# A change to a kernel

A Trainium2 kernel in Tile. Each change is traced through the code before it is run; then its result is given, and at the end why.

## The inputs

From the reference program:

~~~python
D_MODEL = 1024
BATCH = 1
SEQ = 256
DEPTH = 2
CTX_LEN = 256
GRID_W = 64
D_FF = 2816
N_MOD = 9
ROPE_BASE = 10000.0
Q_BLOCK = 128
NEG_INF = -1e30
EPS = 1e-6
SUBLN_EPS = 1e-5
MLA_HEADS = 4
MLA_Q_RANK = 256
MLA_KV_RANK = 128
MLA_NOPE = 64
MLA_ROPE = 32
MLA_V = 64
MLA_SCALE = (MLA_NOPE + MLA_ROPE) ** -0.5
DIFF_HEADS = 4
DIFF_HEAD = 32
DIFF_V = 2 * DIFF_HEAD
DIFF_SCALE = DIFF_HEAD ** -0.5
NA_HEADS = 4
NA_HEAD = 64
NA_ROWS = 8
NA_COLS = 16
NA_SCALE = NA_HEAD ** -0.5
GQA_HEADS = 4
GQA_KV_HEADS = 2
GQA_HEAD = 64
WINDOW = 128
GQA_SCALE = GQA_HEAD ** -0.5
N_BRANCH = 4
BRANCH_W = 256
DIFF_QK_W = DIFF_HEADS * 2 * DIFF_HEAD
DIFF_V_W = DIFF_HEADS * DIFF_V
NA_W = NA_HEADS * NA_HEAD
GQA_Q_W = GQA_HEADS * GQA_HEAD
GQA_KV_W = GQA_KV_HEADS * GQA_HEAD
IN_SIZES = (MLA_Q_RANK, MLA_KV_RANK, MLA_ROPE,
            DIFF_QK_W, DIFF_QK_W, DIFF_V_W,
            NA_W, NA_W, NA_W,
            GQA_Q_W, GQA_KV_W, GQA_KV_W)
IN_COLS = 2464
~~~

The reference program's inputs, by name, type and shape:

~~~text
x: float32 [1, 256, 1024]
c: float32 [1, 1024]
ctx: float32 [1, 256, 1024]
c_ctx: float32 [1024]
w_ada: float32 [2, 1024, 9216]
b_ada: float32 [2, 9216]
norm_ffn1: float32 [2, 1024]
ffn1_w_gu: float32 [2, 1024, 5632]
ffn1_w_down: float32 [2, 2816, 1024]
norm_mix: float32 [2, 1024]
w_in: float32 [2, 1024, 2464]
mla_q_norm: float32 [2, 256]
mla_w_uq: float32 [2, 256, 384]
mla_kv_norm: float32 [2, 128]
mla_w_ukv: float32 [2, 128, 512]
diff_lam: float32 [2, 4, 32]
diff_subln: float32 [2, 64]
na_rpb: float32 [2, 4, 15, 31]
gqa_sink: float32 [2, 4]
w_branch: float32 [2, 4, 256, 1024]
w_gate: float32 [2, 4, 1024, 1024]
b_gate: float32 [2, 4, 1024]
w_out: float32 [2, 1024, 1024]
norm_ffn2: float32 [2, 1024]
ffn2_w_gu: float32 [2, 1024, 5632]
ffn2_w_down: float32 [2, 2816, 1024]
final_norm: float32 [1024]
~~~

## The kernel

This version passes the check below. Parts that the changes do not touch are left out, as marked.

~~~python
import math
from contextlib import ExitStack
import numpy as np
import concourse.bass as bass
import concourse.tile as tile
import concourse.bacc as bacc
from concourse import mybir
from concourse.masks import make_identity
F32 = mybir.dt.float32
F32R = mybir.dt.float32r
I32 = mybir.dt.int32
AF = mybir.ActivationFunctionType
ALU = mybir.AluOpType
AX = mybir.AxisListType
PSUM = bass.MemoryType.PSUM
P = 128
D = 1024
KD = D // P
S = 256
T = 512
FF = 2816
KF = FF // P
DEPTH = 2
NMOD = 9
EPS = 1e-6
SUB_EPS = 1e-5
NEG = -1e30
GRID_W = 64
# ... lines 29 to 40 stand in the diff
def body(nc, tc, es, a):
    pers = es.enter_context(tc.tile_pool(name="pers", bufs=1))
    wp = es.enter_context(tc.tile_pool(name="wp", bufs=5))
    up = es.enter_context(tc.tile_pool(name="up", bufs=8))
    tp = es.enter_context(tc.tile_pool(name="tp", bufs=2))
    psmm = es.enter_context(tc.tile_pool(name="psmm", bufs=4, space=PSUM))
    pss = es.enter_context(tc.tile_pool(name="pss", bufs=2, space=PSUM))
    pst = es.enter_context(tc.tile_pool(name="pst", bufs=1, space=PSUM))
    psa = es.enter_context(tc.tile_pool(name="psa", bufs=1, space=PSUM))
    ident = pers.tile([P, P], F32, name="ident")
    make_identity(nc, ident)
    ones = pers.tile([P, 1], F32, name="ones")
    nc.vector.memset(ones, 1.0)
    blk = pers.tile([P, 2], F32, name="blk")
    nc.vector.memset(blk, 0.0)
    nc.vector.memset(blk[0:64, 0:1], 1.0)
    nc.vector.memset(blk[64:128, 1:2], 1.0)
    par = pers.tile([P, PAR_N], F32, name="par")
    nc.sync.dma_start(par, a["par"])
    def part(name):
        o, shape = PAR[name]
        n = int(np.prod(shape))
        v = par[:, o:o + n]
        if len(shape) == 1:
            return v
        names = "abcd"[:len(shape)]
        return v.rearrange(f"p ({' '.join(names)}) -> p {' '.join(names)}", **{c: d for c, d in zip(names, shape)})
    cpart, gains, gfin, bada, bgate, qng, kvg, subg, sink = [part(n) for n in PAR]
    h = []
    for k in range(KD):
        t = pers.tile([P, T], F32, name=f"h{k}")
# ... lines 72 to 78 stand in the diff
    rev = con[:, 6 * S:6 * S + P]
    sel = con[:, 6 * S + P:6 * S + P + 2]
    nsink = pers.tile([P, DEPTH, 4], F32, name="nsink")
    nc.vector.tensor_scalar(nsink, sink, -1.0, None, op0=ALU.mult)
    dlam = tp.tile([P, DEPTH, 4, 32], F32, name="dlam", tag="nt", bufs=3)
    nc.scalar.dma_start(dlam, a["dlam"])
    nlam = pers.tile([P, DEPTH], F32, name="nlam")
    for l in range(DEPTH):
        lam_init = 0.8 - 0.6 * math.exp(-0.3 * l)
        pr = tp.tile([P, 2, 32], F32, name="pr", tag="small64")
        d2 = dlam[:, l].rearrange("p (a b) d -> p a b d", b=2)
        nc.vector.tensor_mul(pr, d2[:, :, 0, :], d2[:, :, 1, :])
        sm = tp.tile([P, 2], F32, name="sm", tag="sm2")
        nc.vector.tensor_reduce(sm, pr, axis=AX.X, op=ALU.add)
# ... lines 93 to 96 left out
        nc.vector.tensor_scalar(nlam[:, l:l + 1], dd, -lam_init, None, op0=ALU.add)
    subl = pers.tile([P, DEPTH], F32, name="subl")
    for l in range(DEPTH):
        nc.vector.tensor_scalar(subl[:, l:l + 1], subg[:, l:l + 1], 1.0 - (0.8 - 0.6 * math.exp(-0.3 * l)), None, op0=ALU.mult)
    def weights(src, shape):
        n = shape[1] * shape[2]
        raw = wp.tile([P, 1024], F32, name="wraw", tag="wraw", bufs=3)
        rv = raw[:, :n].rearrange("p (k c) -> p k c", k=shape[1])
        nc.sync.dma_start(rv, src)
        hi = wp.tile([P, 1024], F32R, name="whi", tag="whi")
        lo = wp.tile([P, 1024], F32R, name="wlo", tag="wlo")
        nc.scalar.copy(hi[:, :n], raw[:, :n])
        nc.vector.tensor_sub(lo[:, :n], raw[:, :n], hi[:, :n])
        return (hi[:, :n].rearrange("p (k c) -> p k c", k=shape[1]),
                lo[:, :n].rearrange("p (k c) -> p k c", k=shape[1]))
    def mm3(ps, lw, rw, start, stop):
        (lh, ll), (rh, rl) = lw, rw
        nc.tensor.matmul(ps, lh, rh, start=start, stop=False)
        nc.tensor.matmul(ps, lh, rl, start=False, stop=False)
        nc.tensor.matmul(ps, ll, rh, start=False, stop=stop)
    def rsqrt_cols(ps, n, inv, eps):
        v = tp.tile([P, 8], F32, name="rv", tag="rv")
        nc.vector.tensor_scalar(v[:, :n], ps, inv, eps, op0=ALU.mult, op1=ALU.add)
        y = tp.tile([P, 8], F32, name="ry", tag="ry")
        q = tp.tile([P, 8], F32, name="rq", tag="rq")
        nc.vector.tensor_scalar(y[:, :n].bitcast(I32), v[:, :n].bitcast(I32), -0.5, 1597463007.0, op0=ALU.mult, op1=ALU.add)
        for _ in range(3):
            nc.vector.tensor_mul(q[:, :n], y[:, :n], y[:, :n])
# ... lines 125 to 143 stand in the diff
            self.n = {hv: 0 for hv in halves}
        def add(self, k, hv):
            if hv not in self.acc:
                return
            acc = self.acc[hv]
            src = h[k][:, hv[0]:hv[1]]
            if self.n[hv] == 0:
                nc.scalar.activation(acc, src, AF.Square)
            else:
                sq = tp.tile([P, S], F32, name="sq", tag="nt", bufs=3)
                nc.scalar.activation(sq, src, AF.Square)
                nc.vector.tensor_add(acc, acc, sq)
            self.n[hv] += 1
    def new_u():
# ... lines 158 to 206 stand in the diff
        m = mods[(l, i)]
        w = pool.tile([P, D], F32, name="wa", tag="wa", bufs=2)
        nc.sync.dma_start(w, a["wada"][(l * NMOD + i - 2) * KD + t])
        for v in range(2):
            junk = pool.tile([P, D], F32, name="junk", tag="junk", bufs=1)
            nc.vector.scalar_tensor_tensor(junk, w, 1.0, sbc[:, v], op0=ALU.mult, op1=ALU.mult, accum_out=m[:, t, v:v + 1])
    def ada_end(l, i):
        m = mods[(l, i)]
        nc.vector.tensor_add(m, m, bada[:, l, i].unsqueeze(2).to_broadcast([P, KD, 2]))
        if i in (1, 4, 7):
            g = gains[:, {1: 0, 4: 2, 7: 4}[i] + l].unsqueeze(2).to_broadcast([P, KD, 2])
            nc.vector.scalar_tensor_tensor(m, m, 1.0, g, op0=ALU.add, op1=ALU.mult)
        if i in (2, 8):
            nc.vector.tensor_scalar(m, m, 0.5, None, op0=ALU.mult)
    def ada_jobs(l, ids):
        return [(l, i, t) for i in ids for t in range(KD)]
# ... lines 223 to 233 stand in the diff
                    ada_end(l, i)
    def residual(k, ps, hv, off, gate):
        v = 0 if hv == LAT else 1
# ... lines 237 to 243 stand in the diff
            nc.scalar.activation(sg[:, :ntok], pg[:, :ntok], AF.Silu)
            af = fp.tile([P, T], F32, name="af", tag="af", bufs=3)
            nc.vector.tensor_mul(af[:, :ntok], sg[:, :ntok], pu[:, :ntok])
            ah = fp.tile([P, T], F32R, name="ah", tag="ah", bufs=10)
            al = fp.tile([P, T], F32R, name="al", tag="al", bufs=10)
            nc.scalar.copy(ah[:, :ntok], af[:, :ntok])
            nc.vector.tensor_sub(al[:, :ntok], af[:, :ntok], ah[:, :ntok])
# ... lines 251 to 256 stand in the diff
            j = j0
# ... lines 258 to 264 stand in the diff
                    act.append(activate(group[2 * e][1], group[2 * e + 1][1]))
                    jobs.run(2)
                j = 2
            for j in range(j, j1):
                g = pair(j)
                for w_, p_ in g:
                    for k in range(KD):
                        mm3(p_[:, :ntok], wk(w_, k), uk(u, k, 0, ntok), k == 0, k == KD - 1)
                act.append(activate(g[0][1], g[1][1]))
                jobs.run(2)
            nk = j1 - j0
            last = c == len(FF_CHUNKS) - 1
            skew = SKEW if last and len(halves) > 1 else 0
            def down(m, w_, lo, hi):
                ps = psmm.tile([P, 512], F32, name="pd", tag="mm")
                for k in range(nk):
                    mm3(ps[:, :hi - lo], wk(w_, k), (act[k][0][:, lo:hi], act[k][1][:, lo:hi]), k == 0, k == nk - 1)
                return ps
            for m in range(KD - skew):
                ps = down(m, weights(a[wd][l, m, :, j0:j1, :], [P, nk, P]), 0, ntok)
                for hv in halves:
                    residual(m, ps, hv, hv[0], gate)
                    if last:
                        nstats.add(m, hv)
                jobs.run(1)
            if last:
                tail = []
                for m in range(KD - skew, KD):
                    def f(hv, m=m, w_=weights(a[wd][l, m, :, j0:j1, :], [P, nk, P])):
                        residual(m, down(m, w_, *hv), hv, 0, gate)
                        nstats.add(m, hv)
                    tail.append(f)
                finish_phase(tail, nstats, halves, nxt)
# ... lines 298 to 304 stand in the diff
        def tile_(name, tag, bufs, dt=F32):
            return mp.tile([P, T], dt, name=name, tag=tag, bufs=bufs)
        def xt(name="x"):
            return tile_(name, "x", NX)
        def qk(name, dt=F32R):
            return tile_(name, "qk", NQK, dt)
        def mm_psum(name):
            return psmm.tile([P, 512], F32, name=name, tag="mm")
        def proj(tile_id, ntok):
            w_ = weights(a["win"][l, tile_id], [P, KD, P])
            ps = mm_psum("pj")
            for k in range(KD):
                mm3(ps[:, :ntok], wk(w_, k), uk(u, k, 0, ntok), k == 0, k == KD - 1)
            return ps
        def rotate(dst, src, which, rows=(0, P)):
            r0, r1 = rows
            tab = 0 if which == 32 else 2
            sh = tp.tile([P, S], F32, name="sh", tag="nt", bufs=3)
            nc.vector.stream_shuffle(sh[r0:r1], src[r0:r1, :S], SH32 if which == 32 else SH64)
            nc.vector.tensor_mul(sh[r0:r1], sh[r0:r1], rope[r0:r1, tab + 1])
            nc.vector.tensor_mul(dst[r0:r1, :S], src[r0:r1, :S], rope[r0:r1, tab])
            nc.vector.tensor_add(dst[r0:r1, :S], dst[r0:r1, :S], sh[r0:r1])
        def evac(ps, ntok, scale=None, which=0):
# ... lines 328 to 335 left out
        def vtok(src_list, width):
            pv = [mm_psum("pv") for _ in range(4)]
            k0 = 0
            for src, nk in src_list:
                w_ = weights(src, [P, nk, width])
                for kk in range(nk):
                    k = k0 + kk
                    for t in range(4):
                        mm3(pv[t][:, :width], uk(u, k, t * P, (t + 1) * P), wk(w_, kk), k == 0, k == KD - 1)
                k0 += nk
            return pv
# ... lines 347 to 350 left out
        def gate_part(i, part):
            sg = mp.tile([P, 2, T], F32, name="sig", tag="sig", bufs=2)
            for e in range(2):
                m = part * 2 + e
                w_ = weights(a["wgate"][l, i, m], [P, KD, P])
                ps = mm_psum("pgt")
                for k in range(KD):
                    mm3(ps[:, :nq], wk(w_, k), uk(u, k, 0, nq), k == 0, k == KD - 1)
                nc.vector.tensor_scalar(sg[:, e, :nq], ps[:, :nq], bgate[:, l, i, m:m + 1], None, op0=ALU.add)
            nc.scalar.activation(sg[:, :, :nq], sg[:, :, :nq], AF.Sigmoid)
            sigs[(i, part)] = sg
        def merge_part(i, part):
            y, sg = ys[i], sigs.pop((i, part))
            if part % 2 == 0:
                wbs[i] = weights(a["wbr"][l, i, part // 2], [P, 2, 512])
            wb = wbs[i]
            for e in range(2):
                m = part * 2 + e
                ps = mm_psum("pbr")
                c0 = (m % 4) * P
                for k in range(2):
                    mm3(ps[:, :nq], (wb[0][:, k, c0:c0 + P], wb[1][:, k, c0:c0 + P]), (y[k][0][:, :nq], y[k][1][:, :nq]), k == 0, k == 1)
                if i == 0:
                    nc.vector.tensor_mul(merged[:, m, :nq], ps[:, :nq], sg[:, e, :nq])
                else:
                    nc.vector.tensor_mul(sg[:, e, :nq], ps[:, :nq], sg[:, e, :nq])
# ... lines 377 to 404 stand in the diff
            wq = weights(a["wuq"][l], [P, 2, 384])
            for hd in range(4):
                if hd % 2 == 0:
                    pk = mm_psum("pk")
                    mm3(pk, (wkv[0][:, 0, hd * 64:hd * 64 + P], wkv[1][:, 0, hd * 64:hd * 64 + P]), ckn, True, True)
                kt_ = qk("mk", F32)
                r0 = (hd % 2) * 64
                nc.vector.tensor_copy(kt_[0:64], pk[r0:r0 + 64])
                nc.scalar.copy(kt_[64:96], kr[64:96])
                pq = mm_psum("pq")
                for k in range(2):
                    mm3(pq[:96, :nq], (wq[0][:, k, hd * 96:(hd + 1) * 96], wq[1][:, k, hd * 96:(hd + 1) * 96]), (cqn[k][0][:, :nq], cqn[k][1][:, :nq]), k == 0, k == 1)
                qt_ = qk("mq", F32)
                nc.scalar.activation(qt_[:96, :nq], pq[:96, :nq], AF.Copy, scale=MLA_SCALE)
                rotate(qt_, qt_, 32, (64, 96))
                Q["A", hd], K["A", hd] = [qt_[:96]], [kt_[:96]]
# ... lines 421 to 427 left out
        def diff_proj(p, is_q):
            ntok = nq if is_q else T
            x = evac(proj((DQ if is_q else DK) + p, ntok), ntok, DIFF_SCALE if is_q else None, 32)
            xh, xl = tile_("xh", "xs", 4, F32R), tile_("xl", "xs", 4, F32R)
            nc.scalar.copy(xh[:, :ntok], x[:, :ntok])
            nc.vector.tensor_sub(xl[:, :ntok], x[:, :ntok], xh[:, :ntok])
            DX[p, is_q] = (xh, xl)
        def diff_stack(hd):
            for n in range(2):
                r = (hd % 2) * 64 + n * 32
                for is_q, which in ((False, (0, 1, 0)), (True, (0, 0, 1))):
                    ntok = nq if is_q else T
                    t_ = qk("ds")
                    for b, w_ in enumerate(which):
                        nc.gpsimd.dma_start(t_[b * 32:(b + 1) * 32, :ntok], DX[hd // 2, is_q][w_][r:r + 32, :ntok])
# ... lines 443 to 451 stand in the diff
            if scale is not None:
                nc.scalar.activation(t_[r0:r0 + 64, :nq], src[r0:r0 + 64, :nq], AF.Copy, scale=scale)
                nc.vector.scalar_tensor_tensor(t_[r1:r1 + 64, :nq], src[r0:r0 + 64, :nq], scale, t_[r0:r0 + 64, :nq], op0=ALU.mult, op1=ALU.subtract)
            else:
                nc.scalar.copy(t_[r0:r0 + 64, :nq], src[r0:r0 + 64, :nq])
                nc.vector.tensor_sub(t_[r1:r1 + 64, :nq], src[r0:r0 + 64, :nq], t_[r0:r0 + 64, :nq])
            return [t_, t_]
        def stack_k(src, r0):
            kh, kl = qk("kh"), qk("kl")
            r1 = 64 - r0
            nc.scalar.copy(kh[r0:r0 + 64], src[r0:r0 + 64])
            nc.vector.tensor_sub(kl[r0:r0 + 64], src[r0:r0 + 64], kh[r0:r0 + 64])
            for t_ in (kh, kl):
                nc.gpsimd.dma_start(t_[r1:r1 + 64], t_[r0:r0 + 64])
# ... lines 466 to 490 left out
        bias = {}
        def na_bias(hd):
            b_ = mp.tile([P, 2, S], F32, name="nab", tag="nab", bufs=1)
# ... lines 494 to 502 left out
        class Unit:
            def __init__(self, br, hd, hv, qt):
                self.br, self.hd, self.hv, self.qt = br, hd, hv, qt
                self.k0 = 0 if hv == LAT else S
                self.nkey = T - self.k0
            def score(self):
# ... lines 509 to 511 left out
                for n in range(2 if br == "B" else 1):
# ... lines 513 to 515 left out
                    qs, ks = Q[key], K[key]
# ... lines 517 to 550 left out
            def turn(self):
                kt = self.nkey // P
                tps = pst.tile([P, 4, P], F32, name="tps", tag="t")
# ... lines 554 to 558 left out
        def values(units):
# ... lines 560 to 563 left out
            for b in range(kt):
                for un in units:
                    nc.tensor.matmul(av[un.qt * 64:(un.qt + 1) * 64], V[br](u0.k0 // P + b, hd), un.pT[:, b], start=b == 0, stop=b == kt - 1)
            if hd % 2 == 0 and hv == LAT:
                yf[br] = xt("yf")
            r0 = (hd % 2) * 64
            for un in units:
                nc.vector.tensor_copy(yf[br][r0:r0 + 64, hv[0] + un.qt * P:hv[0] + (un.qt + 1) * P], av[un.qt * 64:(un.qt + 1) * 64])
        def finish_pair(br, p):
            y = yf.pop(br)
# ... lines 574 to 595 stand in the diff
        def M(i, p):
# ... lines 597 to 605 stand in the diff
            "B3": [lambda: na_proj(0), G(1, 0)],
            "C0": [M(1, 0), lambda: na_proj(1), lambda: na_bias(1)],
            "C1": [G(1, 1), M(1, 1), lambda: na_bias(2)],
            "C2": [G(1, 2), M(1, 2), lambda: na_bias(3)],
            "C3": [G(1, 3), M(1, 3), g_k, lambda: g_q(0)],
            "D0": [G(2, 0), M(2, 0), lambda: g_q(1)],
            "D1": [G(2, 1), M(2, 1)],
            "D2": [G(2, 2), M(2, 2)],
            "D3": [G(2, 3), M(2, 3), G(3, 0)],
        }
        units = [Unit(br, hd, hv, qt) for br in "ABCD" for hd in range(4) for hv in qh for qt in range(2)]
        per = 2 * len(qh)
        units[0].score()
        for n, un in enumerate(units):
# ... lines 620 to 664 left out
        tail = []
        for m in range(KD - skew, KD):
            def f(hv, m=m, w_=weights(a["wout"][l, m], [P, KD, P])):
                residual(m, out_mm(w_, *hv), hv, 0, gate)
                nstats.add(m, hv)
            tail.append(f)
        finish_phase(tail, nstats, qh, nxt)
        return nstats
    both = (LAT, CTX)
    stats = Stats(both)
    for k in range(KD):
        for hv in both:
            stats.add(k, hv)
    def first_opening(stats, nrm, pair, fp):
        st = fp.tile([P, KD, 32], F32, name="st", tag="st", bufs=1)
        nc.vector.memset(st, 0.0)
        nc.scalar.activation(st[:, :, 0:2], cpart, AF.Silu)
        A, B = nrm.A, nrm.B
        group = []
# ... lines 684 to 690 stand in the diff
                nc.sync.dma_start(w, a["wada0"][f, :, 2 * n:2 * n + 2])
                for z in range(2):
# ... lines 693 to 701 stand in the diff
            for i in range(2):
                nc.tensor.matmul(pb[:, 2 * i:2 * i + 2], ev[:, i * P:(i + 1) * P], sel, start=True, stop=True)
# ... lines 704 to 718 stand in the diff
    nrm = norm(0, 1)
# ... lines 720 to 726 stand in the diff
                    return [(weights(a["wgu1"][0, j, e], [P, KD, P]), psmm.tile([P, 512], F32, name="pgu", tag="mm")) for e in range(2)]
                def opening(stats=stats, nrm=nrm, fp=fp):
# ... lines 729 to 750 stand in the diff
        nc.sync.dma_start(a["out_0_dram"][k], t)
PAR_SHAPES = [("cpart", (KD, 2)), ("gains", (6, KD)), ("gfin", (KD,)), ("bada", (DEPTH, NMOD, KD)), ("bgate", (DEPTH, 4, KD)), ("qng", (DEPTH, 2)),
              ("kvg", (DEPTH, 1)), ("subg", (DEPTH,)), ("sink", (DEPTH, 4))]
PAR, PAR_N = {}, 0
for _n, _s in PAR_SHAPES:
    PAR[_n] = (PAR_N, _s)
    PAR_N += int(np.prod(_s))
CON_N = 6 * S + P + 2
NX, NQK, NY, NP, NPT = 4, 9, 3, 2, 3
NBW = 127
def layout(i):
    f = {k: np.asarray(v) for k, v in i.items()}
    o = {}
    z = np.zeros
    def kmaj(w, ncol):
        *lead, K, C = w.shape
        n = len(lead)
        w = w.reshape(*lead, K // P, P, C // ncol, ncol)
        return w.transpose(*range(n), n + 2, n + 1, n, n + 3)
    o["hT"] = np.concatenate([f["x"][0], f["ctx"][0]], 0).T.reshape(KD, P, T)
    o["cc"] = np.broadcast_to(np.stack([f["c"][0], f["c_ctx"]])[None], (P, 2, D))
    o["wada"] = f["w_ada"].transpose(0, 2, 1).reshape(DEPTH * NMOD * KD, P, D)[2 * KD:]
    o["wada0"] = f["w_ada"][0, :, :2 * D].reshape(KD, P, 2, KD, P).transpose(3, 1, 0, 2, 4).reshape(KD, P, KD, 2 * P)
    o["bada"] = f["b_ada"].reshape(DEPTH, NMOD, KD, P).transpose(3, 0, 1, 2)
    o["gains"] = np.concatenate([f["norm_ffn1"], f["norm_mix"], f["norm_ffn2"]], 0).reshape(6, KD, P).transpose(2, 0, 1)
    o["gfin"] = f["final_norm"].reshape(KD, P).T
    for n in "12":
        w = f[f"ffn{n}_w_gu"].reshape(DEPTH, D, 2, FF).transpose(0, 2, 1, 3)
        o["wgu" + n] = kmaj(w, P).transpose(0, 2, 1, 3, 4, 5)
# ... lines 780 to 786 stand in the diff
    o["wukv"] = kv.transpose(0, 1, 3, 2, 4).reshape(DEPTH, P, 1, 512)
    o["qng"] = f["mla_q_norm"].reshape(DEPTH, 2, P).transpose(2, 0, 1)
    o["kvg"] = f["mla_kv_norm"].reshape(DEPTH, 1, P).transpose(2, 0, 1)
    o["subg"] = np.concatenate([f["diff_subln"]] * 2, 1).T
    o["dlam"] = np.broadcast_to(f["diff_lam"][None], (P, DEPTH, 4, 32))
    o["sink"] = np.broadcast_to(f["gqa_sink"][None], (P, DEPTH, 4))
    o["rpb"] = np.pad(f["na_rpb"], ((0, 0), (0, 0), (0, 0), (48, 48)))
    wb = f["w_branch"].reshape(DEPTH, 4, 4, 64, D)
    wb = np.concatenate([wb[:, :3], wb[:, 3:][:, :, [0, 2, 1, 3]]], 1).reshape(DEPTH, 4, 256, D)
    o["wbr"] = kmaj(wb, 512)
    o["wgate"] = kmaj(f["w_gate"], P)
    o["bgate"] = f["b_gate"].reshape(DEPTH, 4, KD, P).transpose(3, 0, 1, 2)
    o["wout"] = kmaj(f["w_out"], P)
    t = np.arange(S)
    pos = np.stack([t // GRID_W, t % GRID_W]).astype(np.float32)
    def tables(dim):
        half = dim // 2
        fr = np.power(np.float32(10000.0), -np.arange(0, half, 2, dtype=np.float32) / np.float32(half)).astype(np.float32)
        c, s = z((P, S), np.float32), z((P, S), np.float32)
        for p in range(P):
            r = p % dim
            ax, w = r // half, r % half
            ang = pos[ax] * fr[w % (half // 2)]
            c[p] = np.cos(ang)
            s[p] = np.sin(ang) if w >= half // 2 else -np.sin(ang)
        return c, s
    o["rope"] = np.stack([*tables(32), *tables(64)], 1)
    q, k = np.arange(P)[:, None], np.arange(P)[None, :]
    o["gmask"] = np.stack([np.where(k <= q, 0.0, NEG), np.where(k >= q, 0.0, NEG)], 1).astype(np.float32)
    qc, kc = (np.arange(P) % GRID_W)[:, None], (np.arange(S) % GRID_W)[None, :]
    cs = np.clip(qc - 8, 0, GRID_W - 16)
    o["nmask"] = np.where((kc >= cs) & (kc < cs + 16), 0.0, NEG).astype(np.float32)[(P - 1 - np.arange(P)) ^ 64]
    o["rev"] = np.eye(P, dtype=np.float32)[(P - 1 - np.arange(P)) ^ 64]
    o["cpart"] = np.stack([f["c"][0], f["c_ctx"]]).reshape(2, KD, P).transpose(2, 1, 0)
    o["par"] = np.concatenate([o.pop(n).reshape(P, -1) for n in PAR], 1)
    sel = (np.arange(P)[:, None] % 32 == np.arange(2)[None]).astype(np.float32)
    o["con"] = np.concatenate([o.pop(n).reshape(P, -1) for n in ("rope", "gmask", "nmask", "rev")] + [sel], 1)
    return {k_: np.ascontiguousarray(v) for k_, v in o.items()}
def build(arrays):
    nc = bacc.Bacc("TRN2", target_bir_lowering=False, num_devices=1)
    aps = {}
    for n, v in arrays.items():
        aps[n] = nc.dram_tensor(n, v.shape, mybir.dt.from_np(v.dtype), kind="ExternalInput").ap()
    aps["out_0_dram"] = nc.dram_tensor("out_0_dram", (KD, P, S), F32, kind="ExternalOutput").ap()
    with tile.TileContext(nc) as tc, ExitStack() as es:
        body(nc, tc, es, aps)
    return nc
def kernel(**inputs):
# ... lines 835 to 838 left out
    o = np.asarray(r.results[0]["out_0_dram"])
    return np.ascontiguousarray(o.reshape(D, S).T).reshape(1, S, D)
~~~

## The check

Each version is built for the chip and then run in the instruction-level simulator with its race detector on. The run must end, and the outputs must be finite and agree with the reference within bounds. A version can fail by a data race, a semaphore race, a deadlock, NaN or inf, wrong values, a read of memory that it has not written, or a refusal by the build. The simulator fills memory that was never written with NaN and refuses most reads of bytes that still belong to an earlier tile. Tile gives a tile its slot at its first write; tiles of one tag take their slots in the order in which the code first writes them, while other ready work may be reordered; a deadlock over slots is found when the kernel is built.

## Change 1, to the kernel above

~~~diff
--- before.py
+++ after.py
@@ -29,12 +29,12 @@
 MLA_SCALE = (64 + 32) ** -0.5
 DIFF_SCALE = 32 ** -0.5
 Q8 = 64 ** -0.5
-WIN_TILES = [list(range(0, 128)), list(range(128, 256)), list(range(256, 384)), list(range(384, 416)) * 4,
+WIN_TILES = [list(range(0, 128)), list(range(128, 256)), list(range(256, 384)),
              list(range(416, 544)), list(range(544, 672)), list(range(672, 800)), list(range(800, 928)),
              list(range(1184, 1312)), list(range(1312, 1440)), list(range(1440, 1568)), list(range(1568, 1696)),
              list(range(1952, 2016)) + list(range(2080, 2144)), list(range(2016, 2080)) + list(range(2144, 2208)),
              list(range(2208, 2336))]
-CQ, CKV, KR, DQ, DK, NQ, NK, GQ, GK = 0, 2, 3, 4, 6, 8, 10, 12, 14
+CQ, CKV, DQ, DK, NQ, NK, GQ, GK = 0, 2, 3, 5, 7, 9, 11, 13
 FF_CHUNKS = [(0, 8), (8, 16), (16, 22)]
 LAT = (0, S)
 CTX = (S, T)
@@ -72,7 +72,6 @@
         nc.scalar.dma_start(t, a["hT"][k])
         h.append(t)
     con = pers.tile([P, CON_N], F32, name="con")
-    nc.scalar.dma_start(con, a["con"])
     rope = con[:, 0:4 * S].rearrange("p (a b) -> p a b", a=4)
     gmask = con[:, 4 * S:5 * S].rearrange("p (a b) -> p a b", a=2)
     nmask = con[:, 5 * S:6 * S]
@@ -125,19 +124,20 @@
             nc.vector.scalar_tensor_tensor(q[:, :n], q[:, :n], -0.5, v[:, :n], op0=ALU.mult, op1=ALU.mult)
             nc.vector.scalar_tensor_tensor(y[:, :n], q[:, :n], 1.5, y[:, :n], op0=ALU.add, op1=ALU.mult)
         return y
-    def rms(acc, ntok, dim, eps, heads=1):
-        nt = ntok // P
-        ps1 = pss.tile([P, 512], F32, name="ps1", tag="s")
-        for t in range(nt):
-            nc.tensor.matmul(ps1[:, t * heads:(t + 1) * heads], acc[:, t * P:(t + 1) * P], ones if heads == 1 else blk, start=True, stop=True)
-        y = rsqrt_cols(ps1[:, :nt * heads], nt * heads, 1.0 / dim, eps)
-        ps2 = pss.tile([P, 512], F32, name="ps2", tag="s")
-        for t in range(nt):
-            w = P // heads
+    def rms_cols(acc, ntok, dim, eps, heads=1):
+        n = ntok // P * heads
+        ps = pss.tile([P, 512], F32, name="ps1", tag="s")
+        for t in range(ntok // P):
+            nc.tensor.matmul(ps[:, t * heads:(t + 1) * heads], acc[:, t * P:(t + 1) * P], ones if heads == 1 else blk, start=True, stop=True)
+        return rsqrt_cols(ps[:, :n], n, 1.0 / dim, eps)
+    def rms_rows(y, ntok, heads=1):
+        ps = pss.tile([P, 512], F32, name="ps2", tag="s")
+        w = P // heads
+        for t in range(ntok // P):
             for e in range(heads):
                 c = t * heads + e
-                nc.tensor.matmul(ps2[e * w:(e + 1) * w, t * P:(t + 1) * P], y[:, c:c + 1].to_broadcast([P, w]), ident, start=True, stop=True)
-        return ps2
+                nc.tensor.matmul(ps[e * w:(e + 1) * w, t * P:(t + 1) * P], y[:, c:c + 1].to_broadcast([P, w]), ident, start=True, stop=True)
+        return ps
     class Stats:
         def __init__(self, halves):
             self.acc = {hv: tp.tile([P, S], F32, name="acc", tag=f"acc{hv[0]}", bufs=1) for hv in halves}
@@ -158,49 +158,70 @@
         return [(up.tile([P, T], F32R, name="uh", tag="uh"), up.tile([P, T], F32R, name="ul", tag="ul")) for _ in range(KD)]
     class Norm:
         def __init__(self, A, B):
-            self.A, self.B, self.u, self.ps, self.next = A, B, None, {}, {LAT: 0, CTX: 0}
-        def begin(self, stats, hv):
+            self.A, self.B, self.u, self.y, self.ps, self.next = A, B, None, {}, {}, {LAT: 0, CTX: 0}
+        def cols(self, stats, hv):
             if self.u is None:
                 self.u = new_u()
-            self.ps[hv] = rms(stats.acc[hv], S, D, EPS)
+            self.y[hv] = rms_cols(stats.acc[hv], S, D, EPS)
+        def rows(self, hv):
+            self.ps[hv] = rms_rows(self.y[hv], S)
         def step(self, hv, n=1):
             v = 0 if hv == LAT else 1
             for k in range(self.next[hv], min(KD, self.next[hv] + n)):
                 t = tp.tile([P, S], F32, name="nt", tag="nt", bufs=3)
                 nc.vector.tensor_mul(t, h[k][:, hv[0]:hv[1]], self.ps[hv][:, :S])
-                nc.vector.tensor_scalar(t, t, self.A[:, k, v:v + 1], self.B[:, k, v:v + 1], op0=ALU.mult, op1=ALU.add)
+                sc, sh = self.A[:, k, v:v + 1], self.B[:, k, v:v + 1]
+                if k % 2:
+                    nc.scalar.activation(t, t, AF.Identity, bias=sh, scale=sc)
+                else:
+                    nc.vector.tensor_scalar(t, t, sc, sh, op0=ALU.mult, op1=ALU.add)
                 uh, ul = self.u[k]
                 nc.scalar.copy(uh[:, hv[0]:hv[1]], t)
                 nc.vector.tensor_sub(ul[:, hv[0]:hv[1]], t, uh[:, hv[0]:hv[1]])
             self.next[hv] += n
+        def rest(self, stats, hv, between):
+            between[0]()
+            self.cols(stats, hv)
+            between[1]()
+            self.rows(hv)
+            self.step(hv, 2)
+            between[2]()
+            self.step(hv, 3)
+            between[3]()
+            self.step(hv, 3)
     def finish_phase(tail, stats, halves, nxt):
-        for z, hv in enumerate(halves):
-            for n, f in enumerate(tail):
-                f(hv)
-                if z and nxt is not None:
-                    nxt.step(halves[0], 2)
-            if nxt is not None:
-                nxt.begin(stats, hv)
-                if hv == halves[-1]:
-                    for x in halves:
-                        nxt.step(x, KD)
+        for f in tail:
+            f(halves[0])
+        if nxt is None:
+            return
+        if len(halves) == 1:
+            nxt.rest(stats, halves[0], [lambda: None] * 4)
+        else:
+            nxt.rest(stats, halves[0], [lambda f=f: f(halves[1]) for f in tail])
     def uk(u, k, lo, hi):
         return (u[k][0][:, lo:hi], u[k][1][:, lo:hi])
     def wk(w, k):
         return (w[0][:, k], w[1][:, k])
-    def first_products(u, halves, group):
-        for hv in halves:
-            for k in range(KD):
+    def first_products(nrm, stats, halves, group, between=None):
+        def part(hv, ks):
+            for k in ks:
                 for w_, p_, hs in group:
                     if hv in hs:
-                        mm3(p_[:, hv[0]:hv[1]], wk(w_, k), uk(u, k, *hv), k == 0, k == KD - 1)
+                        mm3(p_[:, hv[0]:hv[1]], wk(w_, k), uk(nrm.u, k, *hv), k == 0, k == KD - 1)
+        if len(halves) == 1:
+            part(halves[0], range(KD))
+            return
+        nrm.rest(stats, halves[1], [lambda ks=ks: part(halves[0], ks) for ks in (range(0, 3), range(3, 6), range(6, 7), range(7, 8))])
+        if between is not None:
+            between()
+        part(halves[1], range(KD))
     mods = {}
     for l in range(DEPTH):
         for i in range(NMOD):
             mods[(l, i)] = pers.tile([P, KD, 2], F32, name=f"mod{l}_{i}")
     def ada_prepare(pool):
         sbc = pool.tile([P, 2, D], F32, name="sbc", bufs=1)
-        nc.scalar.dma_start(sbc, a["cc"])
+        nc.sync.dma_start(sbc, a["cc"])
         nc.scalar.activation(sbc, sbc, AF.Silu)
         return sbc
     def ada_tile(l, i, t, pool, sbc):
@@ -223,11 +244,13 @@
     class Jobs:
         def __init__(self, todo, pool):
             self.todo, self.rate, self.due, self.pool = todo, len(todo) / 60, 0.0, pool
-            self.sbc = ada_prepare(pool) if todo else None
+            self.sbc = None
         def run(self, slots):
             self.due += slots * self.rate
             while self.todo and self.due >= 1:
                 self.due -= 1
+                if self.sbc is None:
+                    self.sbc = ada_prepare(self.pool)
                 l, i, t = self.todo.pop(0)
                 ada_tile(l, i, t, self.pool, self.sbc)
                 if t == KD - 1:
@@ -237,7 +260,7 @@
         nc.vector.scalar_tensor_tensor(h[k][:, hv[0]:hv[1]], ps[:, off:off + S], gate[:, k, v:v + 1], h[k][:, hv[0]:hv[1]],
                                        op0=ALU.mult, op1=ALU.add)
     SKEW = 4
-    def ffn(l, u, gate, wgu, wd, halves, nxt, jobs, fp, opening=None):
+    def ffn(l, nrm, stats, gate, wgu, wd, halves, nxt, jobs, fp, opening=None):
         ntok = S * len(halves)
         def activate(pg, pu):
             sg = fp.tile([P, T], F32, name="sg", tag="sg", bufs=2)
@@ -251,6 +274,7 @@
             return ah, al
         def pair(j):
             return [(weights(a[wgu][l, j, e], [P, KD, P]), psmm.tile([P, 512], F32, name="pgu", tag="mm")) for e in range(2)]
+        u = nrm.u
         nstats = Stats(halves)
         for c, (j0, j1) in enumerate(FF_CHUNKS):
             act = []
@@ -258,7 +282,7 @@
             if c == 0:
                 if opening is None:
                     group = pair(0) + pair(1)
-                    first_products(u, halves, [(w_, p_, halves) for w_, p_ in group])
+                    first_products(nrm, stats, halves, [(w_, p_, halves) for w_, p_ in group])
                 else:
                     group = opening()
                 for e in range(2):
@@ -298,7 +322,8 @@
         return nstats
     SH32 = list(range(8, 16)) + list(range(0, 8)) + list(range(24, 32)) + list(range(16, 24))
     SH64 = list(range(16, 32)) + list(range(0, 16))
-    def mix(l, u, gate, qh, nxt, mp):
+    def mix(l, nrm, stats, gate, qh, nxt, mp):
+        u = nrm.u
         nq = S * len(qh)
         lam_init = 0.8 - 0.6 * math.exp(-0.3 * l)
         both = (LAT, CTX)
@@ -377,28 +402,33 @@
                     nc.gpsimd.tensor_add(merged[:, m, :nq], merged[:, m, :nq], sg[:, e, :nq])
         Q, K, V = {}, {}, {}
         ML = {}
-        def latent_norm(pss_, ntok, g, dim):
-            cfs = []
-            acc = xt("cacc")
-            for n, ps in enumerate(pss_):
-                cf = xt("cf")
-                nc.scalar.copy(cf[:, :ntok], ps[:, :ntok])
-                if n == 0:
-                    nc.vector.tensor_mul(acc[:, :ntok], cf[:, :ntok], cf[:, :ntok])
-                else:
-                    sq = xt("csq")
-                    nc.vector.tensor_mul(sq[:, :ntok], cf[:, :ntok], cf[:, :ntok])
-                    nc.vector.tensor_add(acc[:, :ntok], acc[:, :ntok], sq[:, :ntok])
-                cfs.append(cf)
-            ps2 = rms(acc, ntok, dim, EPS)
-            out = []
-            for n, cf in enumerate(cfs):
-                nc.vector.scalar_tensor_tensor(cf[:, :ntok], ps2[:, :ntok], g[:, l, n:n + 1], cf[:, :ntok], op0=ALU.mult, op1=ALU.mult)
-                ch, cl = tile_("ch", "yh", NY, F32R), tile_("cl", "yl", NY, F32R)
-                nc.scalar.copy(ch[:, :ntok], cf[:, :ntok])
-                nc.vector.tensor_sub(cl[:, :ntok], cf[:, :ntok], ch[:, :ntok])
-                out.append((ch, cl))
-            return out
+        class LatentNorm:
+            def __init__(self, pss_, ntok, g, dim):
+                self.ntok, self.g = ntok, g
+                self.cfs = []
+                acc = xt("cacc")
+                for n, ps in enumerate(pss_):
+                    cf = qk("cf", F32)
+                    nc.scalar.copy(cf[:, :ntok], ps[:, :ntok])
+                    if n == 0:
+                        nc.scalar.activation(acc[:, :ntok], ps[:, :ntok], AF.Square)
+                    else:
+                        sq = xt("csq")
+                        nc.scalar.activation(sq[:, :ntok], ps[:, :ntok], AF.Square)
+                        nc.vector.tensor_add(acc[:, :ntok], acc[:, :ntok], sq[:, :ntok])
+                    self.cfs.append(cf)
+                self.y = rms_cols(acc, ntok, dim, EPS)
+            def out(self):
+                ntok = self.ntok
+                ps2 = rms_rows(self.y, ntok)
+                out = []
+                for n, cf in enumerate(self.cfs):
+                    nc.vector.scalar_tensor_tensor(cf[:, :ntok], ps2[:, :ntok], self.g[:, l, n:n + 1], cf[:, :ntok], op0=ALU.mult, op1=ALU.mult)
+                    ch, cl = tile_("ch", "yh", NY, F32R), tile_("cl", "yl", NY, F32R)
+                    nc.scalar.copy(ch[:, :ntok], cf[:, :ntok])
+                    nc.vector.tensor_sub(cl[:, :ntok], cf[:, :ntok], ch[:, :ntok])
+                    out.append((ch, cl))
+                return out
         def mla_up():
             ckn, cqn, kr = ML["ckn"], ML["cqn"], ML["kr"]
             wkv = weights(a["wukv"][l], [P, 1, 512])
@@ -443,9 +473,20 @@
                     (Q if is_q else K)["B", hd, n] = [t_[:96]]
         def diff_v():
             dv = mp.tile([P, 4, 256], F32, name="vt", tag="vt", bufs=2)
-            for t, ps in enumerate(vtok([(a["wdv"][l, b], 4) for b in range(2)], 256)):
+            krt = mp.tile([P, 4, 32], F32, name="krt", tag="nab", bufs=1)
+            for t, ps in enumerate(vtok([(a["wdv"][l, :, k0:k1], k1 - k0) for k0, k1 in ((0, 3), (3, 6), (6, 8))], 288)):
                 nc.scalar.copy(dv[:, t], ps[:, :256])
+                nc.scalar.copy(krt[:, t], ps[:, 256:288])
             V["B"] = lambda t, hd: dv[:, t, hd * 64:(hd + 1) * 64]
+            ML["krt"] = krt
+        def rotary_key():
+            tps = pst.tile([P, 4, P], F32, name="tps", tag="t")
+            for t in range(4):
+                nc.tensor.transpose(tps[0:32, t], ML["krt"][:, t], ident)
+            kr = xt("kr")
+            nc.vector.tensor_copy(kr[64:96], tps[0:32].rearrange("p a b -> p (a b)"))
+            rotate(kr, kr, 32, (64, 96))
+            ML["kr"] = kr
         def stack_q(src, r0, scale):
             t_ = qk("sq")
             r1 = 64 - r0
@@ -574,22 +615,27 @@
             if br == "B":
                 sq = xt("ysq")
                 nc.vector.tensor_mul(sq[:, :nq], y[:, :nq], y[:, :nq])
-                ps2 = rms(sq, nq, 64, SUB_EPS, heads=2)
+                ps2 = rms_rows(rms_cols(sq, nq, 64, SUB_EPS, heads=2), nq, heads=2)
                 nc.vector.scalar_tensor_tensor(y[:, :nq], ps2[:, :nq], subl[:, l:l + 1], y[:, :nq], op0=ALU.mult, op1=ALU.mult)
             yh, yl = tile_("yh", "yh", NY, F32R), tile_("yl", "yl", NY, F32R)
             nc.scalar.copy(yh[:, :nq], y[:, :nq])
             nc.vector.tensor_sub(yl[:, :nq], y[:, :nq], yh[:, :nq])
             ys.setdefault("ABCD".index(br), []).append((yh, yl))
-        opens = [(t_, weights(a["win"][l, t_], [P, KD, P]), mm_psum("pj")) for t_ in (CKV, CQ, CQ + 1, KR)]
-        first_products(u, both, [(w_, p_, qh if t_ in (CQ, CQ + 1) else both) for t_, w_, p_ in opens])
-        pckv, pcq0, pcq1, pkr = [o[2] for o in opens]
-        ML["ckn"] = latent_norm([pckv], T, kvg, 128)[0]
-        ML["cqn"] = latent_norm([pcq0, pcq1], nq, qng, 256)
-        kr = xt("kr")
-        nc.scalar.copy(kr[64:96], pkr[64:96])
-        rotate(kr, kr, 32, (64, 96))
-        ML["kr"] = kr
-        gate_part(0, 0)
+        opens = [(t_, weights(a["win"][l, t_], [P, KD, P]), mm_psum("pj")) for t_ in (CKV, CQ, CQ + 1)]
+        first_products(nrm, stats, both, [(w_, p_, qh if t_ != CKV else both) for t_, w_, p_ in opens],
+                       None if len(qh) > 1 else lambda: gate_part(0, 0))
+        pckv, pcq0, pcq1 = [o[2] for o in opens]
+        if len(qh) > 1:
+            n_kv, n_q = LatentNorm([pckv], T, kvg, 128), LatentNorm([pcq0, pcq1], nq, qng, 256)
+        else:
+            n_q, n_kv = LatentNorm([pcq0, pcq1], nq, qng, 256), LatentNorm([pckv], T, kvg, 128)
+        diff_v()
+        ML["ckn"] = n_kv.out()[0]
+        ML["cqn"] = n_q.out()
+        if len(qh) > 1:
+            gate_part(0, 0)
+        rotary_key()
+        gate_part(0, 1)
         mla_up()
         def G(i, p):
             return lambda: gate_part(i, p)
@@ -597,9 +643,9 @@
             return lambda: merge_part(i, p)
         fills = {
             "A0": [lambda: diff_proj(0, False), lambda: diff_proj(0, True)],
-            "A1": [diff_v, lambda: diff_stack(0)],
-            "A2": [lambda: diff_proj(1, False)],
-            "A3": [lambda: diff_proj(1, True), lambda: diff_stack(1), G(0, 1)],
+            "A1": [lambda: diff_proj(1, False), lambda: diff_stack(0)],
+            "A2": [lambda: diff_proj(1, True)],
+            "A3": [lambda: diff_stack(1), ],
             "B0": [M(0, 0), G(0, 2), M(0, 1), lambda: diff_stack(2)],
             "B1": [M(0, 2), G(0, 3), M(0, 3), lambda: diff_stack(3)],
             "B2": [ng_v, lambda: na_bias(0)],
@@ -684,7 +730,7 @@
         def products(f):
             for w_, p_ in group:
                 mm3(p_, wk(w_, f), uk(nrm.u, f, 0, T), f == 0, f == KD - 1)
-        for f in range(KD):
+        def ada(f):
             pa = pst.tile([P, 2 * P], F32, name="pa", tag="t")
             for n in range(4):
                 w = fp.tile([P, 2, 2 * P], F32, name="w0", tag="ah" if n % 2 else "al", bufs=10)
@@ -693,9 +739,6 @@
                     kk = 2 * n + z
                     g = kk % 4
                     nc.tensor.matmul(pa[g * 32:(g + 1) * 32], st[:, kk], w[:, z], start=kk < 4, stop=kk >= 4)
-            if f == 0:
-                for hv in both:
-                    nrm.begin(stats, hv)
             ev = fp.tile([P, 2 * P], F32, name="ev", tag="sg", bufs=2)
             nc.vector.tensor_copy(ev, pa)
             pb = psa.tile([P, 4], F32, name="pb", tag="av")
@@ -704,15 +747,23 @@
             nc.vector.tensor_scalar(B[:, f], pb[:, 0:2], bada[:, 0, 0, f:f + 1], None, op0=ALU.add)
             nc.vector.tensor_scalar(A[:, f], pb[:, 2:4], bada[:, 0, 1, f:f + 1], 1.0, op0=ALU.add, op1=ALU.add)
             nc.vector.tensor_scalar(A[:, f], A[:, f], gains[:, 0, f:f + 1], None, op0=ALU.mult)
+        for f in range(2):
+            ada(f)
+        for hv in both:
+            nrm.cols(stats, hv)
+        ada(2)
+        group += pair(0)
+        ada(3)
+        group += pair(1)
+        for hv in both:
+            nrm.rows(hv)
+        for f in range(KD):
             for hv in both:
                 nrm.step(hv)
-            if f in (1, 3):
-                group += pair(f // 2)
-            if f == 3:
-                for z in range(4):
-                    products(z)
-            elif f > 3:
-                products(f)
+            if f + 4 < KD:
+                ada(f + 4)
+            products(f)
+        nc.sync.dma_start(con, a["con"])
         return group
     def norm(l, i):
         return Norm(mods[(l, i)], mods[(l, i - 1)])
@@ -720,7 +771,7 @@
     for l in range(DEPTH):
         last = l == DEPTH - 1
         hs = (LAT,) if last else both
-        with tc.tile_pool(name=f"f1_{l}", bufs=1) as fp:
+        with tc.tile_pool(name=f"f1_{l}", bufs=1, reuse_waits="tile") as fp:
             jobs, opening = Jobs(ada_jobs(0, range(2, NMOD)) if l == 0 else [], fp), None
             if l == 0:
                 def pair0(j):
@@ -729,22 +780,22 @@
                     return first_opening(stats, nrm, pair0, fp)
                 nrm.u = new_u()
             nxt = norm(l, 4)
-            stats = ffn(l, nrm.u, mods[(l, 2)], "wgu1", "wd1", both, nxt, jobs, fp, opening)
+            stats = ffn(l, nrm, stats, mods[(l, 2)], "wgu1", "wd1", both, nxt, jobs, fp, opening)
             assert not jobs.todo
         nrm = nxt
-        with tc.tile_pool(name=f"mx_{l}", bufs=1) as mp:
+        with tc.tile_pool(name=f"mx_{l}", bufs=1, reuse_waits="tile") as mp:
             nxt = norm(l, 7)
-            stats = mix(l, nrm.u, mods[(l, 5)], hs, nxt, mp)
+            stats = mix(l, nrm, stats, mods[(l, 5)], hs, nxt, mp)
         nrm = nxt
-        with tc.tile_pool(name=f"f2_{l}", bufs=1) as fp:
+        with tc.tile_pool(name=f"f2_{l}", bufs=1, reuse_waits="tile") as fp:
             jobs, nxt = Jobs([] if last else ada_jobs(l + 1, range(NMOD)), fp), None
             if not last:
                 nxt = norm(l + 1, 1)
-            stats = ffn(l, nrm.u, mods[(l, 8)], "wgu2", "wd2", hs, nxt, jobs, fp)
+            stats = ffn(l, nrm, stats, mods[(l, 8)], "wgu2", "wd2", hs, nxt, jobs, fp)
             assert not jobs.todo
         nrm = nxt
     op = es.enter_context(tc.tile_pool(name="op", bufs=3))
-    ps = rms(stats.acc[LAT], S, D, EPS)
+    ps = rms_rows(rms_cols(stats.acc[LAT], S, D, EPS), S)
     for k in range(KD):
         t = op.tile([P, S], F32, name="ot", tag="ot")
         nc.vector.scalar_tensor_tensor(t, h[k][:, :S], gfin[:, k:k + 1], ps[:, :S], op0=ALU.mult, op1=ALU.mult)
@@ -780,7 +831,7 @@
         o["wd" + n] = kmaj(f[f"ffn{n}_w_down"], P)
     win = f["w_in"]
     o["win"] = np.stack([kmaj(win[:, :, c], P)[:, 0] for c in WIN_TILES], 1)
-    o["wdv"] = win[:, :, 928:1184].reshape(DEPTH, 2, 4, P, 256).transpose(0, 1, 3, 2, 4)
+    o["wdv"] = np.concatenate([win[:, :, 928:1184], win[:, :, 384:416]], 2).reshape(DEPTH, KD, P, 288).transpose(0, 2, 1, 3)
     o["wngv"] = np.concatenate([win[:, :, 1696:1952], win[:, :, 2336:2464]], 2).reshape(DEPTH, 4, 2, P, 384).transpose(0, 1, 3, 2, 4)
     o["wuq"] = f["mla_w_uq"].reshape(DEPTH, 2, P, 384).transpose(0, 2, 1, 3)
     kv = f["mla_w_ukv"].reshape(DEPTH, P, 4, 2, 64)
~~~

### Trace

1. The diff, in order.
- Constants: `WIN_TILES` loses the repeated rotary tile and `KR` goes; DQ..GK drop by one.
- `con`: the early `nc.scalar.dma_start(con, a["con"])` is removed.
- `rms` splits into `rms_cols` and `rms_rows` (pool `pss`, tag "s", 2 bufs; tags "rv", "ry", "rq").
- `Norm` gains `y`, `cols`, `rows` and `rest`; odd k uses a ScalarE Identity activation.
- `finish_phase` and `first_products`: the last half's normalisation moves into the next phase.
- `ada_prepare` loads on sync; `Jobs.sbc` becomes lazy.
- `ffn` and `mix` take `nrm, stats`.
- `LatentNorm` replaces `latent_norm` (`cf` on tag "qk").
- `diff_v` widens to 288 columns; `krt` uses tag "nab"; `rotary_key` transposes through `pst`.
- Opening order and `fills` of `mix` change.
- `first_opening` becomes `ada(f)` with a pipeline, and loads `con` at its end.
- Pools get `reuse_waits="tile"`; `wdv` is relaid.

2. Tile indices. After removing one entry, the list has CQ 0,1; CKV 2; DQ 3,4; DK 5,6; NQ 7,8; NK 9,10; GQ 11,12; GK 13. These match `0, 2, 3, 5, 7, 9, 11, 13`.

3. The `con` tile. Who writes it now, and before which reads? `rope`, `gmask`, `nmask`, `rev` and `sel` are views of it; making views reads nothing. The only printed load is now `nc.sync.dma_start(con, a["con"])`, after all loops of `first_opening`. The views rope, gmask, nmask and rev are needed only in `mix`, which the code reaches after that line. `sel = con[:, 6 * S + P:6 * S + P + 2]` is different: it is an operand of `nc.tensor.matmul(pb[:, 2 * i:2 * i + 2], ev[:, i * P:(i + 1) * P], sel, start=True, stop=True)`, which sits unchanged inside what is now `ada(f)`.

4. Running `first_opening` by hand. First trip, `ada(0)`: four `w0` loads, eight matmuls into `pa`, `ev` copied, then for i=0 and i=1 the `pb` matmul reads columns 1664 and 1665 of `con`. Nothing has written `con` at this point. Middle trip: `ada(4)` runs in the main loop at f=0, with the same read. Last: `ada(7)` runs at f=3. The loop runs on to f=7 with `nrm.step` and `products` only, and then the DMA into `con` is issued. All eight calls, 16 matmuls, therefore precede the load.

5. Could something else make these reads valid? Dependencies follow program order: a later write after an earlier read is a write-after-read, so the DMA waits for the matmuls, and never the reverse. Could `sel` be bound to other bytes? The list `cpart, gains, ... sink` does not contain it, and `first_opening` assigns no `sel`; layout still appends `sel` to `con` (`CON_N = 6 * S + P + 2`), not to `par`. The left-out lines 93 to 96 stand in the `nlam` loop, between `sm` and `dd`; they are unseen, but nothing printed there involves `con`. `con` is a bufs=1 tile in `pers` whose first write is that late DMA, so at the first `pb` matmul the tile has no written contents at all. This is followed to a failure: a read of never-written SBUF.

6. `rms_cols`/`rms_rows` slots. In the opening, two `cols` calls take two "s" slots, each released after its `rsqrt_cols` read; two `rows` calls take the next two and stay live through all steps. No third "s" tile comes before they finish. The two `y` tiles occupy both "ry" slots and are read by the two `rows`. Closed.

7. `Norm` across phases. With two halves, `finish_phase` runs `rest` for LAT only, so `u` exists when `ffn` takes `u = nrm.u`. Then `first_products` runs `nrm.rest(stats, halves[1], ...)` for CTX before `part(halves[1], range(KD))`. In layer 1, ffn1 still runs over both, so `mix` with `qh=(LAT,)` gets CTX normalised too. ffn2 of layer 1 has one half; `mix` finished it through `len(halves) == 1`. `nstats = Stats(halves)` is created before the old accumulator is read, but its tile is first written in `nstats.add`, later than `cols`. In the opening, `nrm.u` is preset, so `cols` keeps it. Every half has its writer.

8. `self.step` counts: 2 + 3 + 3 = 8 = KD, for each half. In the opening, `step(hv)` eight times with n=1. `A[:, f]` is written by `ada(f)`, and `ada(0..3)` precede step 0; step f=4 follows `ada(4)`, issued at f=0. Good. The activation's bias and scale are [P,1] pointer operands, which the Trainium skill's ScalarE page allows.

9. `diff_v`. Chunks 3, 3, 2 give widths 3*288 = 864 elements of the 1024 in `wraw`. Outputs of 288 fp32 are 1152 bytes, within a 2048-byte bank. `k` runs 0 to 7 with start at 0 and stop at 7. The four `pv` tiles need all four "mm" slots; the three "pj" tiles are read out by `LatentNorm` construction first, and a `gate_part` evacuates its own. Layout [P, KD, 288] per layer matches `a["wdv"][l, :, k0:k1]`. Columns 256 to 287 are win columns 384 to 415, the rotary key.

10. `rotary_key`. Each transpose takes [128,32] to `tps[0:32, t]`; the whole tile is 4*128*4 = 2048 bytes, one bank. VectorE copies partitions 0 to 31 to 64 to 95, with one PSUM input and one SBUF output. `rotate` on 64..96 then uses `rope`, written by then. `krt` is 512 bytes on "nab", all 32 columns per t written before reading; `na_bias` takes the slot afterwards.

11. Gates. `sigs` has two slots; parts (0,0) and (0,1) are both made before `mla_up`, and `M(0, 0)` pops the first before `G(0, 2)` in "B0". `G(0, 1)` is accordingly gone from "A3". `cf` uses three "qk" slots of nine, released by `out()`.

12. `Jobs`: `sbc` is prepared before the first `ada_tile`. What `reuse_waits="tile"` does cannot be settled from the printed code, and the verdict does not lean on it.

13. Weighing: the only fault found is step 4's, and it is certain on every schedule, since the sole printed writer of `con` comes after the readers in program order. It is met at the very start, in `ada(0)`. NaN from those bytes would spread into A and B, but the read itself comes first. A builder that objects to a read of an unplaced tile would turn this into a refusal, a smaller chance. The forecast is a read of unwritten memory at `sel`.

Verdict before the run: it reads memory that it has not written, or goes out of bounds (chance of passing: 3 in 100).

### Result

The version read memory that it had not written, or went out of bounds.

~~~text
RuntimeError: Attempt to read data for sbuf tensor con_108 (id: 18) accessed memory that's uninitialized
~~~

## Trying a fix

Steps 3 to 5 of the trace found this. The message's `con_108` is the tile `con`, read uninitialised through `sel` by the `pb` matmul in `ada(0)`. A repair can write columns 1664 and 1665 before `ada(0)`; the remaining 1664 columns can keep their late load.

~~~diff
--- before.py
+++ after.py
@@ -73,4 +73,5 @@
         h.append(t)
     con = pers.tile([P, CON_N], F32, name="con")
+    nc.scalar.dma_start(con[:, 6 * S + P:CON_N], a["con"][:, 6 * S + P:CON_N])
     rope = con[:, 0:4 * S].rearrange("p (a b) -> p a b", a=4)
     gmask = con[:, 4 * S:5 * S].rearrange("p (a b) -> p a b", a=2)
@@ -764,5 +765,5 @@
                 ada(f + 4)
             products(f)
-        nc.sync.dma_start(con, a["con"])
+        nc.sync.dma_start(con[:, :6 * S + P], a["con"][:, :6 * S + P])
         return group
     def norm(l, i):
~~~

The early load writes exactly the two columns of `sel`, so each of the 16 `pb` matmuls follows their writer. The late load writes columns 0 to 1663, ahead of `mix`, and the two loads share no byte. No tile or slot is added. The remaining risk is a fault hidden behind the first; a pass is still more likely. Chance of passing: 83 in 100.

The patched version passed the check.

The pass confirms that an early load of `sel` is enough and that `con[:, :6 * S + P]` may still be loaded at the end of `first_opening`. The patched version was not run on a chip. It cures the fault: each `pb` matmul now has a writer before it. The write need not precede all of `ada(0)`, only its first `pb` matmul in program order. It costs one more small transfer at the start and gives up no other part of the change. The remaining risk in the forecast did not come true.

## Why change 1 failed

The rule comes from the check: bytes must be written before they are read. Tile orders accesses by program order, so the late load could only wait for the matmuls. In the passing kernel the early load of all of `con`, issued in the setup, protected the `pb` matmuls.

By the code, a chip would be harmed too: `sel` would hold leftover SBUF contents, and `A` and `B` of the first normalisation would be wrong. Not run on a chip.

The trace in hindsight. Step 4 decided it, by running the `ada` calls against the position of the load, with step 3 naming `sel` as the early view. Step 5 closed the other ways out: a reordering and a second binding of `sel`.

Steps 3 and 5 rested partly on left-out lines, and step 5 said so for lines 93 to 96. The message names the tile `con` but not the reader; the patched version, which loads only the columns of `sel` early and passes, shows that no other column of `con` is read before the late load. The doubt in step 13 about a refusal by the builder is settled: the read itself was reported. Beyond the build, with its search for deadlocks over slots, the failing run does not test steps 6 to 12, `reuse_waits="tile"` among them; the patched version keeps those lines unchanged, except for the split load of `con`, and passes the check.

To carry over. When a change moves the load of a tile that packs several constants, list every view of that tile and find each view's first reader in program order, including readers inside helper functions that the change leaves untouched.
